# A change to a kernel

A Trainium2 kernel in raw Bass. Each change is traced through the code before it is run; then its result is given, and at the end why.

## The inputs

From the reference program:

~~~python
D_MODEL = 1024
BATCH = 1
SEQ = 256
DEPTH = 1
N_MIXERS = 2
RMS_EPS = 1e-5
SSD_EXPAND = 2
SSD_D_INNER = SSD_EXPAND * D_MODEL
SSD_HEADDIM = 64
SSD_N_HEADS = SSD_D_INNER // SSD_HEADDIM
SSD_N_GROUPS = 4
SSD_HEADS_PER_GROUP = SSD_N_HEADS // SSD_N_GROUPS
SSD_D_STATE = 128
SSD_D_CONV = 4
SSD_CHUNK = 128
SSD_GN = SSD_N_GROUPS * SSD_D_STATE
SSD_CONV_DIM = SSD_D_INNER + 2 * SSD_GN
SSD_IN_DIM = SSD_D_INNER + SSD_CONV_DIM + SSD_N_HEADS
DA_HEAD_DIM = 64
DA_N_HEADS = D_MODEL // (2 * DA_HEAD_DIM)
DA_Q_BLOCK = 128
MEM_LEN = 256
XA_N_HEADS = 4
XA_HEAD_DIM = D_MODEL // XA_N_HEADS
N_EXPERTS = 32
TOP_K = 4
D_FF = D_MODEL
SWIGLU_LIMIT = 7.0
SWIGLU_ALPHA = 1.702
MOE_BLOCK = 256
N_SSD_LAYERS = (DEPTH + N_MIXERS - 1) // N_MIXERS
N_DA_LAYERS = DEPTH // N_MIXERS
kernel_name = 'hybrid_ssd_diffattn_memxattn_moe'
~~~

The reference program's inputs, by name, type and shape:

~~~text
x: float32 [1, 256, 1024]
mem: float32 [1, 256, 1024]
mixer_norm: float32 [1, 1024]
xattn_norm: float32 [1, 1024]
mem_norm: float32 [1, 1024]
ffn_norm: float32 [1, 1024]
ssd_w_in: float32 [1, 1024, 5152]
ssd_conv_w: float32 [1, 4, 3072]
ssd_conv_b: float32 [1, 3072]
ssd_dt_bias: float32 [1, 32]
ssd_a_log: float32 [1, 32]
ssd_d: float32 [1, 32]
ssd_norm: float32 [1, 2048]
ssd_w_out: float32 [1, 2048, 1024]
da_w_qkv: float32 [0, 1024, 3072]
da_lambda_q1: float32 [0, 64]
da_lambda_k1: float32 [0, 64]
da_lambda_q2: float32 [0, 64]
da_lambda_k2: float32 [0, 64]
da_subln: float32 [0, 128]
da_w_o: float32 [0, 1024, 1024]
xa_w_q: float32 [1, 1024, 1024]
xa_w_kv: float32 [1, 1024, 2048]
xa_w_o: float32 [1, 1024, 1024]
moe_w_router: float32 [1, 1024, 32]
moe_b_router: float32 [1, 32]
moe_w_gate_up: float32 [1, 32, 1024, 2048]
moe_b_gate_up: float32 [1, 32, 2048]
moe_w_down: float32 [1, 32, 1024, 1024]
moe_b_down: float32 [1, 32, 1024]
final_norm: float32 [1024]
~~~

## The kernel

This version passes the check below. Parts that the changes do not touch are left out, as marked.

~~~python
from contextlib import ExitStack
import concourse.bass as bass
from concourse import mybir
F32 = mybir.dt.float32
F32R = mybir.dt.float32r
I32 = mybir.dt.int32
U32 = mybir.dt.uint32
ALU = mybir.AluOpType
ACT = mybir.ActivationFunctionType
AX_X = mybir.AxisListType.X
ds = bass.ds
P = 128
SEQ = 256
TC = SEQ // P
D = 1024
# ... lines 16 to 21 left out
NE, TOPK = 32, 4
SLOTS = 64
CHUNKS = SEQ // SLOTS
NCOL = NE * CHUNKS
DUMMY = NCOL
PAIRS = NE // 2
MAX_EXTRA = TOPK * SEQ // (SLOTS + 1)
# ... lines 29 to 31 left out
WP = 4096
EP = 2048
GP, DP = 4, 2
GR = 4
GJ = 2 * GP // GR
# ... lines 37 to 42 stand in the diff
          d_skip, ssd_norm, w_out, xa_w_q, xa_w_kv, xa_w_o, w_router, b_router, w_gate_up, b_gate_up,
          w_down, b_down, final_norm, out):
    with ExitStack() as ctx:
        def sb(name, shape, dt=F32):
            return ctx.enter_context(nc.sbuf_tensor(name, shape, dt))
        def sem(name):
            return ctx.enter_context(nc.semaphore(name))
# ... lines 50 to 58 left out
        def part(base, first, end, r=None, **sizes):
            v = base[:, first:end]
            return v.rearrange(r, **sizes) if r else v
# ... lines 62 to 66 left out
        odd_ring = nc.alloc_sbuf_tensor_at("odd_ring", [P, GP * WP], F32, offset=wring_at + 8 * WP)
# ... lines 68 to 102 left out
        g_ffn = part(sq, 0, D)
# ... lines 104 to 113 left out
        scatT = part(wring, 6144, 6400)
# ... lines 115 to 117 left out
        xn = part(wring, 0, 2048, r="p (t n) -> p t n", t=TC)
        gus = part(wring, 2048, 3072)
        gu = part(wring, 3072, 4096, r="p (a j h s) -> p a j h s", a=2, j=4, h=2)
        yg = part(wring, 2048, 4096, r="p (t n) -> p t n", t=TC)
        ysb = sb("ysb", [P, 512])
        state = ysb
        cst = sb("cst", [P, 4, P])
# ... lines 125 to 130 stand in the diff
        wrt = sb("wrt", [P, KD, NE])
        parT = sb("parT", [P, 168])
        convw_c, convb_c, g_mix, g_xa, g_mem, g_ssd, g_rt = 0, 96, 120, 128, 136, 144, 160
        bguT = sb("bguT", [P, NE * 16])
# ... lines 135 to 138 left out
        nrm = sb("nrm", [P, 6, 2])
        rst = sb("rst", [P, 6, 2])
# ... lines 141 to 152 left out
        mask4 = sb("mask4", [P, TC, NCOL])
        gate = sb("gate", [P, TC, NE])
# ... lines 155 to 158 left out
        nacx = mask4
# ... lines 160 to 164 left out
        col = sb("col", [P, 3])
        cnt = sb("cnt", [P, 3])
        pick = sb("pick", [P, 16])
        lst = sb("lst", [1, 48])
        lst_i = sb("lst_i", [1, 48], I32)
        ps_all = ctx.enter_context(nc.psum_tensor("ps", [P, 8 * 512], F32))
        ps = [ps_all[:, 512 * b:512 * (b + 1)] for b in range(8)]
        sums = ps_all[:, 4 * 512:8 * 512].rearrange("p (t n c) -> p t n c", n=2, t=TC)
        ld_x = [sem(f"ld_x{t}") for t in range(TC)]
        (ld_mem, ld_rows, ld_small, ld_bg, ld_g, ld_bdn, ld_wdt, ld_wrt, cst_step, cst_done) = (
            sem(n) for n in ("ld_mem", "ld_rows", "ld_small", "ld_bg", "ld_g", "ld_bdn", "ld_wdt",
                             "ld_wrt", "cst_step", "cst_done"))
        w_first = sem("w_first")
        w_ready = [sem(f"w_ready{s}") for s in range(3)]
        g_ready = [sem(f"g_ready{s}") for s in range(2 * GP)]
        d_ready = [sem(f"d_ready{s}") for s in range(DP)]
        dl_ready = [sem(f"dl_ready{s}") for s in range(4 * DP)]
        (par_ps, par_sb, std, normed, nt_ps, nt_dve, nt_act, dt_ps, dt_e, dt_s, da_ok, ac_ps,
         u_ps, conv_done, silu_done, z_ps, z_done, xs_ps, xs_done, bt_ps, bt_sb, dec_in, dec_ok) = (
            sem(n) for n in ("par_ps", "par_sb", "std", "normed", "nt_ps", "nt_dve",
# ... lines 185 to 187 left out
        acx_ok, rall_ok, l_ok = sem("acx_ok"), sem("rall_ok"), sem("l_ok")
        (prep_ps, cb_ok, exp_ok, mt_ok, main_ps, st_ok, xde_ok, y_read, u_ok, ssu_ok, kv_ps,
         kv_sb, stdu, un_ok, ut_ps, ut_hi, ut_lo, wo_ps, h_ok) = (
            sem(n) for n in ("prep_ps", "cb_ok", "exp_ok", "mt_ok", "main_ps", "st_ok",
                             "xde_ok", "y_read", "u_ok", "ssu_ok", "kv_ps", "kv_sb", "stdu", "un_ok", "ut_ps",
                             "ut_hi", "ut_lo", "wo_ps", "h_ok"))
        (q_ps, q_sb, sc_ps, nmax, pexp, pn_ok, pT_ps, pT_sb, pv_ps, pv_sb) = (
            sem(n) for n in ("q_ps", "q_sb", "sc_ps", "nmax", "pexp", "pn_ok", "pT_ps", "pT_sb", "pv_ps",
                             "pv_sb"))
        (rt_ps, lmax, rexp, mask_ok, gate_ok, rank_ps, cnt_ps, val_ok, pos_ps, pick_ok, lst_ps, lst_ok) = (
            sem(n) for n in ("rt_ps", "lmax", "rexp", "mask_ok", "gate_ok", "rank_ps", "cnt_ps", "val_ok",
                             "pos_ps", "pick_ok", "lst_ps", "lst_ok"))
        ld_gf, wh_ok, wl_ok, xz_hi, oh_ok = (
            sem(n) for n in ("ld_gf", "wh_ok", "wl_ok", "xz_hi", "oh_ok"))
        tap_ok = sem("tap_ok")
        dtT_ps, dtT_sb = sem("dtT_ps"), sem("dtT_sb")
        wo_half, gu_part = sem("wo_half"), sem("gu_part")
        hT_ps, hT_act, hT_dve, wrt_ok, lgT_ok, lg_ps, mask4_ok, first_ps, lim_ok = (
# ... lines 206 to 211 stand in the diff
        (hot_ok, gath_a, gath_b, xsa_ok, xsb_ok, gu_used, gus_act, gus_dve, t_ps, gate_b, up_b, sg_ok, act_ok, dn_used, y_ok,
         scat_ok, st_ps, sT_ok, fin_ps, stdf, o_ok, ld_out) = (
            sem(n) for n in ("hot_ok", "gath_a", "gath_b", "xsa_ok", "xsb_ok", "gu_used", "gus_act", "gus_dve", "t_ps", "gate_b",
                             "up_b", "sg_ok", "act_ok", "dn_used", "y_ok", "scat_ok", "st_ps", "sT_ok", "fin_ps",
# ... lines 216 to 275 left out
        def gu_slot(n):
            if n < GP:
                return slot(n)
            return part(odd_ring, WP * (n - GP), WP * (n - GP + 1))
        def gu_w(n):
            return gu_slot(n).rearrange("p (k n) -> p k n", k=2)
        def dn_w(s):
            return slot(GP + s).rearrange("p (k n) -> p k n", k=4)
        def dn_last(n):
            return gu_slot(n).rearrange("p (k n) -> p k n", k=4)
        def gu_group(odd, j):
            base = part(odd_ring, 0, GP * WP) if odd else part(ring, 0, GP * WP)
            return base[:, GS * WP * j:GS * WP * (j + 1)].rearrange("p (k n) -> p k n", k=GR)
        gu_rows = w_gate_up.rearrange("e (j p k) n -> e j p k n", p=P, k=GR)
        def gu_dram(e, s, k0, k1):
            return gu_rows[e, s // GS, :, 2 * (s % GS) + k0:2 * (s % GS) + k1, :]
# ... lines 292 to 294 left out
        def load_gate_up(sp, e, odd, s):
            n = GP * odd + s
            sp.dma_start(gu_w(n), gu_dram(e, s, 0, 2)).then_inc(g_ready[n], 16)
        def load_down(sp, e, s):
            sp.dma_start(dn_w(s), dn_dram(e, 4 * s, 4 * s + 4)).then_inc(d_ready[s], 16)
        def load_down_whole(sp, e):
            whole = part(ring, GP * WP, (GP + DP) * WP).rearrange("p (k n) -> p k n", k=KD)
            sp.dma_start(whole, dn_dram(e, 0, KD)).then_inc(d_ready[0], 16)
        def load_gate_up_row(sp, e, odd, s, kk):
            n = GP * odd + s
            sp.dma_start(gu_w(n)[:, kk:kk + 1, :], gu_dram(e, s, kk, kk + 1)).then_inc(g_ready[n], 16)
        def load_down_rows(sp, e, s, half):
            rows = slice(2 * half, 2 * half + 2)
# ... lines 308 to 318 stand in the diff
        @block.sync
        def _(sp):
            for t in range(TC):
                sp.dma_start(h[:, t, :], x[P * t:P * (t + 1), :]).then_inc(ld_x[t], 16)
# ... lines 323 to 351 left out
            sp.dma_start(g_ffn, ffn_norm.partition_broadcast(P)).then_inc(ld_g, 16)
# ... lines 353 to 364 left out
            sp.wait_ge(normed, 2 * 3 + TC)
# ... lines 366 to 369 left out
            for a in range(2):
                sp.wait_ge(gu_part, a + 1)
                sp.dma_start(gu_w(0)[:, 0:1, 1024 * a:1024 * (a + 1)],
                             gu_dram(2, 0, 0, 1)[:, :, 1024 * a:1024 * (a + 1)]).then_inc(g_ready[0], 16)
            for s in range(GP):
                if s:
                    sp.wait_ge(gu_part, s + 2)
                    load_gate_up_row(sp, 2, 0, s, 0)
# ... lines 378 to 385 stand in the diff
                for j in groups:
                    sp.wait_ge(gu_used, 2 * GP * i + (GP * (c - 2) + GS * (j + 1)))
                    load_gate_up_group(sp, e, c % 2, j)
# ... lines 389 to 410 stand in the diff
                sp.wait_ge(gu_used, GP * (NE - 2) + n + 1)
                for half in range(2):
                    k0 = 4 * (n % DP) + 2 * half
                    sp.dma_start(dn_last(n)[:, 2 * half:2 * half + 2, :],
                                 dn_dram(NE - 2 + n // DP, k0, k0 + 2)).then_inc(dl_ready[2 * n + half], 16)
            sp.wait_ge(lst_ok, 1)
            extra = sp.value_load(lst_i[0:1, 32:33], min_val=0, max_val=MAX_EXTRA)
            with sp.If(extra > 0):
                sp.wait_ge(dn_used, DP * NE)
                with sp.Fori(0, EXTRA_PAIRS, 1) as q:
                    for c in range(2):
                        e = sp.value_load(lst_i[0:1, ds(2 * q + (16 + c), 1)], min_val=0, max_val=NE - 1)
                        reload_gate_up(e, q, NE + c)
                        reload_down(e, q, NE + c)
# ... lines 425 to 431 left out
        def _(pool):
# ... lines 433 to 438 left out
            nc.gpsimd.memset(ident, 0.0)
            settle(nc.gpsimd.memset(cst[:, 1:4, :], 1.0))
            nc.gpsimd.affine_select(out=ident, in_=ident, compare_op=ALU.not_equal, fill=1.0, base=0,
# ... lines 442 to 444 left out
            settle(nc.gpsimd.affine_select(out=stri, in_=stri, compare_op=ALU.is_gt, fill=0.0, base=0,
                                           pattern=[[1, P]], channel_multiplier=-1))
            settle(nc.gpsimd.iota(iota_i[:, :], pattern=[[0, 2], [1, SLOTS]], base=1, channel_multiplier=0))
            for chunk in range(CHUNKS):
                r = slice(NE * chunk, NE * (chunk + 1))
                settle(nc.gpsimd.iota(col_i[r, 0:1], pattern=[[0, 1]], base=NE * chunk - DUMMY, channel_multiplier=1))
                settle(nc.gpsimd.iota(col_i[r, 1:2], pattern=[[0, 1]], base=0, channel_multiplier=1))
                least = SLOTS * chunk if chunk else 2 * SEQ
                settle(nc.gpsimd.iota(col_i[r, 2:3], pattern=[[0, 1]], base=least, channel_multiplier=0))
            nc.gpsimd.tensor_copy(iota[:, :], iota_i[:, :])
            nc.gpsimd.tensor_copy(col[:, :], col_i[:, :]).then_inc(cst_done, 1)
            pool.wait_ge(acx_ok, 1)
            pool.wait_ge(z_ps, 6)
            for c in range(TC):
# ... lines 459 to 464 stand in the diff
            def take(n):
                pe.wait_ge(w_ready[wslot_of(n)], 16 * wloads(n))
                return wpiece(n)
            pe.wait_ge(cst_step, 1)
            for _ in range(WARM):
                mm(ps[0][:, 0:P], ones, ones, start=True, stop=True)
            pe.wait_ge(cst_step, 2)
            def parameters(t):
                pe.wait_ge(ld_rows, 112)
                tr(ps[7][:, 0:120], rows_a[0:120, :], ident[0:120, 0:120])
                tr(ps[7][:, 128:176], rows_b[0:48, :], ident[0:48, 0:48]).then_inc(par_ps, 1)
            def norm_transposes(n, src, bank0=0, filler=None):
                for t in range(TC):
                    pe.wait_ge(normed, 2 * n + t + 1)
                    for b in range(4):
                        for k in (2 * b, 2 * b + 1):
                            at_ = (k % 2) * SEQ + t * P
                            last = tr(ps[bank0 + b][:, at_:at_ + P], src[:, t, k * P:(k + 1) * P], ident)
# ... lines 483 to 490 left out
            def dt_and_biases():
                pe.wait_ge(ld_wdt, 16)
                for half in range(2):
                    for j in range(4):
                        last = mm(ps[4][HEADS * j:HEADS * (j + 1), 0:SEQ], wdt[:, 4 * half + j, :],
# ... lines 496 to 498 left out
                for n in range(8):
                    last = tr(ps[5][:, 2 * NE * n:2 * NE * (n + 1)],
# ... lines 501 to 791 left out
            mm(ps[1][:, 0:NE], stri, mask[:, 0, :], start=True, stop=True)
            mm(ps[1][:, NE:2 * NE], stri, mask[:, 1, :], start=True, stop=False)
            mm(ps[1][:, NE:2 * NE], ones, mask[:, 0, :], start=False, stop=True).then_inc(rank_ps, 1)
            keep_warm(0, 2)
            pe.wait_ge(sums_ok, 1)
            G_BANK, D_BANK = 3, 2
            def first_gather(half, ms):
                for m in ms:
                    k = 4 * (m % 2) + 2 * (m // 2) + half
                    for t in range(TC):
                        last = mm(ps[(D_BANK, G_BANK)[half]][:, P * m:P * (m + 1)], xn[:, t, P * k:P * (k + 1)],
# ... lines 803 to 805 left out
            def gather_half(i, pair, half):
                if half == 0:
                    pe.wait_ge(hot_ok, i + (pair + 1))
                else:
                    pe.wait_ge(xsa_ok, i + (pair + 1))
                for m in range(4):
                    k = 4 * (m % 2) + 2 * (m // 2) + half
                    for t in range(TC):
                        last = mm(ps[G_BANK][:, P * m:P * (m + 1)], xn[:, t, P * k:P * (k + 1)],
                                  onehot[:, t, :, :], start=t == 0, stop=t == TC - 1)
                last.then_inc((gath_a, gath_b)[half], 1)
            def scatter_transpose(i, c):
                pe.wait_ge(scat_ok, 2 * i + c)
                for t in range(TC):
                    last = tr(ps[D_BANK][:, P * t:P * (t + 1)], scat[:, t, :], ident)
                last.then_inc(st_ps, 1)
            def gate_up(i, c, expert, first=False):
                for s in range(GP):
# ... lines 824 to 830 stand in the diff
                        for a in range(2):
                            for half in range(2):
                                dealt = w[:, kk, 1024 * a:1024 * (a + 1)].rearrange("p (q h j) -> p h q j", h=2, j=4)
                                last = mm(ps[a][SLOTS * half:SLOTS * (half + 1), :].rearrange("p (q j) -> p q j", j=4),
                                          xs[:, m, c % 2, :], dealt[:, half, :, :], start=s + kk == 0, stop=s + kk == GP)
                            if first and kk == 0 and (s == 0 or a == 1):
                                last.then_inc(gu_part, 1)
                        if first and s == 1 and kk == 0:
                            first_gather(1, (2, 3))
                    last.then_inc(gu_used, 1)
            def transposes(i, c):
                pe.wait_ge(gus_act, 2 * i + (c + 1))
                pe.wait_ge(gus_dve, 2 * i + (c + 1))
                for a in range(2):
                    for j in range(4):
                        c0 = 512 * a + P * j
                        last = tr(ps[a][:, P * j:P * (j + 1)], gus[:, c0:c0 + P], ident)
                    last.then_inc(t_ps, 1)
            def down(i, c):
                pe.wait_ge(act_ok, 2 * i + (c + 1))
                pe.wait_ge(sT_ok, 2 * i + (c + 1))
                for s in range(DP):
                    pe.wait_ge(d_ready[s], (0 if s else 32 * i) + 16 * d_loads(s, c))
                    w = dn_w(s)
                    for kk in range(4):
                        k = 4 * s + kk
                        for half in range(2):
                            last = mm(ps[D_BANK][SLOTS * half:SLOTS * (half + 1), :], act[:, k, :],
                                      w[:, kk, 512 * half:512 * (half + 1)], start=k == 0, stop=k == KD - 1)
                    last.then_inc(dn_used, 1)
            def scatter(i, c, rows=scatT):
                pe.wait_ge(y_ok, 2 * i + (c + 1))
                for t in range(TC):
                    for half in range(2):
                        r = slice(SLOTS * half, SLOTS * (half + 1))
                        last = mm(ps[4 + 2 * t + half][:, :], rows[r, P * t:P * (t + 1)], ysb[r, :], start=False,
                                  stop=True, skip_group_check=True)
                return last
# ... lines 869 to 880 left out
            def last_experts(i):
                scatter_transpose(i, 1)
                pe.wait_ge(gate_b, 2 * i + 1)
                pe.wait_ge(up_b, 2 * i + 1)
                gate_up(i, 1, NE - 1)
                pe.wait_ge(act_ok, 2 * i + 1)
                pe.wait_ge(sT_ok, 2 * i + 1)
                last_down(0, D_BANK, act, (0,))
                transposes(i, 1)
                pe.wait_ge(scat_ok, 2 * i + 2)
                for t in range(TC):
                    last = tr(ps[G_BANK][:, P * t:P * (t + 1)], scat[:, t, :], ident)
                last.then_inc(st_ps, 1)
                last_down(0, D_BANK, act, (1, 2, 3))
                pe.wait_ge(sT_ok, 2 * i + 2)
                pe.wait_ge(act_ok, 2 * i + 2)
                last_down(1, G_BANK, act_last, (0, 1))
# ... lines 898 to 953 stand in the diff
                    gather_half(q, PAIRS, 0)
                    gather_half(q, PAIRS, 1)
                    for c in (NE, NE + 1):
                        pe.wait_ge(gate_b, 2 * q + c)
                        pe.wait_ge(up_b, 2 * q + c)
                        gate_up(q, c, c)
                        transposes(q, c)
                        scatter_transpose(q, c + 1)
                        down(q, c)
                        scatter(q, c)
                tr(ps[0][:, 0:P], ident, ident).then_inc(extra_ps, 1)
        @block.scalar
        def _(act_):
            def fn(out_, in_, func, **kw):
                return nc.scalar.activation(out_, in_, func, **kw)
# ... lines 969 to 972 left out
            def norm_stats(n, src, junk):
                for t in range(TC):
# ... lines 975 to 978 left out
                    fn(junk[:, t, :], src[:, t, :], ACT.Square, accum_out=nrm[:, n, t:t + 1])
                    act_.drain()
                    fn(nrm[:, n, t:t + 1], nrm[:, n, t:t + 1], ACT.Sqrt, bias=eps[:, 0:1],
                       scale=1.0 / D).then_inc(std, 1)
# ... lines 983 to 985 left out
            def first_rows():
                for k in (2, 3, 6, 7):
                    act_.wait_ge(nt_ps, k // 2 + 1)
                    fn(xT[:, k, :], ps[2 + k // 2][:, SEQ * (k % 2):SEQ * (k % 2 + 1)], ACT.Copy,
                       scale=parT[:, g_mix + k:g_mix + k + 1]).then_inc(nt_act, 1)
            def w_hi(n, half):
# ... lines 992 to 997 left out
                fn(hi, raw_, ACT.Copy).then_inc(wh_ok, 1)
# ... lines 999 to 1005 left out
            fn(xz[0], xT[:, :, :], ACT.Copy).then_inc(xz_hi, 1)
# ... lines 1007 to 1059 left out
            fn(btok, ps[7][:, :].rearrange("p (g n) -> p g n", g=GROUPS), ACT.Copy).then_inc(bt_sb, 1)
# ... lines 1061 to 1067 left out
            def state_out(i):
                if i % 2 == 0:
                    act_.wait_ge(main_ps, i + 1)
                    fn(state[:, :], ps[6][:, :], ACT.Copy).then_inc(st_ok, 1)
            def kv_out(i):
                act_.wait_ge(kv_ps, i + 1)
                src = ps[KV_BANK[i]][:, :]
                if i < 4:
                    fn(kT[:, 2 * i:2 * i + 2, :], src.rearrange("p (m s) -> p m s", m=2),
                       ACT.Copy).then_inc(kv_sb, 1)
                else:
                    n = (i - 4) // 2
                    fn(vv[:, i % 2, 512 * n:512 * (n + 1)], src, ACT.Copy).then_inc(kv_sb, 1)
# ... lines 1081 to 1146 left out
            for hd in range(XH):
                act_.wait_ge(pv_ps, hd + 1)
                fn(xo[hd // 2][0][:, 2 * (hd % 2):2 * (hd % 2) + 2, :], ps[hd][:, :].rearrange("p (m s) -> p m s", m=2),
                   ACT.Copy).then_inc(oh_ok, 1)
            w_hi(W_O + 1, 0)
            w_hi(W_O + 1, 1)
            def first_out(half):
                act_.wait_ge((first_ps, gath_b)[half], 1)
                fn(xs[:, 4 * half:4 * half + 4, :, :].rearrange("p m j c -> p (m j c)"), ps[2 + half][:, :],
                   ACT.Copy).then_inc((xsa_ok, xsb_ok)[half], 1)
            def tokens_out(i, pair, half):
                act_.wait_ge((gath_a, gath_b)[half], i + (pair + half))
                fn(xs[:, 4 * half:4 * half + 4, :, :].rearrange("p m j c -> p (m j c)"), ps[3][:, :],
                   ACT.Copy).then_inc((xsa_ok, xsb_ok)[half], 1)
            def scatter_out(i, c):
                act_.wait_ge(st_ps, 2 * i + c)
                fn(scatT[:, :], ps[2][:, 0:SEQ], ACT.Copy).then_inc(sT_ok, 1)
            def gate_out(i, c):
                act_.wait_ge(gu_used, 2 * GP * i + GP * (c + 1))
                fn(gus[:, 0:512].rearrange("p (j q) -> p j q", j=4), ps[0][:, :].rearrange("p (q j) -> p j q", j=4),
                   ACT.Copy).then_inc(gus_act, 1)
# ... lines 1168 to 1170 left out
            def down_out(i, c):
                act_.wait_ge(dn_used, 2 * DP * i + DP * (c + 1))
                fn(ysb[:, :], ps[2][:, :], ACT.Copy).then_inc(y_ok, 1)
            def hT_out(t):
                act_.wait_ge(hT_ps, 2 * t + 1)
                fn(xr[:, 0:4, P * t:P * (t + 1)], ps[2 * t][:, :].rearrange("p (k s) -> p k s", k=4),
                   ACT.Copy).then_inc(hT_act, 1)
            def sum_in(n, t):
                return fn(ps[4 + 2 * t + n][:, :], h[:, t, 512 * n:512 * (n + 1)], ACT.Copy)
# ... lines 1180 to 1183 left out
            fn(xn[:, 1, 0:512], h[:, 1, 0:512], ACT.Square, accum_out=nrm[:, 5, 0:1])
            act_.drain()
            fn(nrm[:, 5, 1:2], nrm[:, 5, 0:1], ACT.Identity, bias=eps[:, 0:1], scale=1.0 / D)
            sum_in(0, 1)
            act_.wait_ge(h_ok, 7)
            fn(xn[:, 0, :], h[:, 0, :], ACT.Square, accum_out=nrm[:, 3, 0:1])
            act_.drain()
            fn(nrm[:, 3, 0:1], nrm[:, 3, 0:1], ACT.Sqrt, bias=eps[:, 0:1], scale=1.0 / D).then_inc(std, 1)
# ... lines 1192 to 1195 left out
            fn(xn[:, 1, 512:1024], h[:, 1, 512:1024], ACT.Square, accum_out=nrm[:, 3, 1:2])
            act_.drain()
            fn(nrm[:, 3, 1:2], nrm[:, 3, 1:2], ACT.Sqrt, bias=nrm[:, 5, 1:2], scale=1.0 / D).then_inc(std, 1)
            sum_in(1, 1).then_inc(sums_ok, 1)
            act_.wait_ge(rt_ps, 1)
            fn(lgT, ps[0][:, 0:SEQ], ACT.Copy).then_inc(lgT_ok, 1)
            act_.wait_ge(lmax, 1)
            for t in range(TC):
                last = fn(gate[:, t, :], lg[:, t, :], ACT.Exp, bias=gsum[:, t, 0:1])
            last.then_inc(rexp, 1)
            first_out(0)
# ... lines 1207 to 1214 stand in the diff
                down_out(i, c - 1)
                sigmoid(i, c)
                if gathers:
                    tokens_out(i, 1, 1)
# ... lines 1219 to 1229 stand in the diff
                act_.wait_ge(dn_used, 2 * DP * i + DP * (c + 1))
                fn(ysb[:, :], ps[bank][:, :], ACT.Copy).then_inc(y_ok, 1)
            scatter_out(PAIRS - 1, 1)
            gate_out(PAIRS - 1, 1)
            act_.wait_ge(st_ps, NE)
            fn(scatT_last[:, :], ps[3][:, 0:SEQ], ACT.Copy).then_inc(sT_ok, 1)
            sigmoid(PAIRS - 1, 1)
            last_down_out(PAIRS - 1, 0, 2)
            last_down_out(PAIRS - 1, 1, 3)
            with act_.If(extra > 0):
                with act_.Fori(0, EXTRA_PAIRS, 1) as q:
                    tokens_out(q, PAIRS, 0)
                    tokens_out(q, PAIRS, 1)
# ... lines 1243 to 1250 left out
            for t in range(TC):
                if t:
                    act_.wait_ge(yg_ok, 1)
                fn(xn[:, t, :].rearrange("p (n c) -> p n c", n=2), sums[:, t, :, :], ACT.Square,
                   accum_out=nrm[:, 4 + t, 0:1]).then_inc(fsum, 1)
                act_.drain()
                fn(rst[:, 4, t:t + 1], nrm[:, 4 + t, 0:1], ACT.Sqrt, bias=eps[:, 0:1],
                   scale=1.0 / D).then_inc(stdf, 1)
            act_.wait_ge(r_ok, 1)
            fn(h[:, 1, 512:1024], yg[:, 1, 512:1024], ACT.Copy, scale=rst[:, 5, 1:2]).then_inc(o_last, 1)
        @block.vector
        def _(dve):
            v = nc.vector
            def norm_chunk(n, t, dst, src, gains=None):
                dve.wait_ge(std, 2 * n + t + 1)
# ... lines 1266 to 1268 left out
            def norm_apply(n, t, dst, src, gains):
                if gains is None:
                    v.tensor_scalar(dst[:, t, :], src[:, t, :], rst[:, n, t:t + 1], None,
                                    ALU.mult).then_inc(normed, 1)
                else:
                    v.scalar_tensor_tensor(out=dst[:, t, :].rearrange("q (k p) -> q k p", k=GR),
                                           in0=src[:, t, :].rearrange("q (p k) -> q k p", k=GR), scalar=rst[:, n, t:t + 1],
                                           in1=gains.rearrange("q (p k) -> q k p", k=GR), op0=ALU.mult,
                                           op1=ALU.mult).then_inc(normed, 1)
            def first_rows():
                for k in (0, 1, 4, 5):
                    dve.wait_ge(nt_ps, k // 2 + 1)
                    v.tensor_scalar(xT[:, k, :], ps[2 + k // 2][:, SEQ * (k % 2):SEQ * (k % 2 + 1)],
                                    parT[:, g_mix + k:g_mix + k + 1], None, ALU.mult).then_inc(nt_dve, 1)
# ... lines 1283 to 1323 left out
            v.tensor_copy(dtT, ps[4][:, 0:SEQ]).then_inc(dtT_sb, 1)
# ... lines 1325 to 1386 left out
            def group_row(i):
                g, c = i // 2, i % 2
                v.tensor_scalar(lrow[:, i % 2, :], nacx[:, c, :], ingrp[:, g:g + 1], None, ALU.mult).then_inc(l_ok, 1)
# ... lines 1390 to 1405 left out
            for n in range(8):
# ... lines 1407 to 1416 left out
                v.tensor_tensor(by_head(yb[:, t, cs]), by_head(ps[4 + t][:, :]), spread(small[:, 2, hs]),
                                ALU.mult).then_inc(xs_done, 1)
            w_lo(KV_PIECE[0], 1)
            def decays(i):
                g, c = i // 2, i % 2
                dve.wait_ge(prep_ps, i + 1)
                v.tensor_tensor(cbm[:, i % 2, :], ps[4][:, 0:P], tri, ALU.mult).then_inc(cb_ok, 1)
                if i + 2 < 2 * GROUPS:
                    group_row(i + 2)
            def state_rows(g):
# ... lines 1427 to 1429 left out
                v.tensor_tensor(by_head(xde), by_head(xd[:, 0, gs]), spread(dec[:, 0, hs]),
                                ALU.mult).then_inc(xde_ok, 1)
            def weigh(i):
                dve.wait_ge(exp_ok, i + 1)
                dve.wait_ge(cb_ok, i + 1)
                v.scalar_tensor_tensor(out=mt[:, i % 2, :, :], in0=mt[:, i % 2, :, :], scalar=1.0,
                                       in1=cbm[:, i % 2, :].unsqueeze(1).to_broadcast([P, HPG, P]), op0=ALU.min,
                                       op1=ALU.mult).then_inc(mt_ok, 1)
# ... lines 1438 to 1441 left out
            for i in range(2 * GROUPS):
# ... lines 1443 to 1455 left out
                v.tensor_tensor(yb[:, c, gs], yb[:, c, gs], ps[5][:, :], ALU.add).then_inc(y_read, 1)
# ... lines 1457 to 1460 left out
                v.tensor_tensor(yb[:, c, gs], yb[:, c, gs], zs[:, c, gs], ALU.mult).then_inc(u_ok, 1)
# ... lines 1462 to 1468 left out
            def u_norm(i):
                g, c = i // 2, i % 2
                gs = slice(GW_ * g, GW_ * (g + 1))
                v.tensor_scalar(yb[:, c, gs], yb[:, c, gs], rsu[:, i:i + 1], None, ALU.mult).then_inc(un_ok, 1)
# ... lines 1473 to 1495 left out
            def add_out(first, t, step=1):
                for n in range(2):
                    dve.wait_ge(wo_ps, first + (2 * t + n if step == 1 else t + step * n))
                    r = h[:, t, 512 * n:512 * (n + 1)]
                    v.tensor_tensor(r, r, ps[4 + 2 * n + t][:, :], ALU.add).then_inc(h_ok, 1)
# ... lines 1501 to 1524 left out
            for hd in range(XH):
                dve.wait_ge(pexp, hd + 1)
                v.reciprocal(att[:, 2, 2 * hd:2 * hd + 2], att[:, 1, 2 * hd:2 * hd + 2])
                dve.drain()
                for t in range(TC):
                    n = 2 * hd + t
                    v.tensor_scalar(pr[:, t, hd, :], pr[:, t, hd, :], att[:, 2, n:n + 1], None,
                                    ALU.mult).then_inc(pn_ok, 1)
# ... lines 1533 to 1545 left out
            v.tensor_tensor(wrt[:, :, :], wrt[:, :, :], parT[:, g_rt:g_rt + KD].unsqueeze(2).to_broadcast([P, KD, NE]),
                            ALU.mult).then_inc(wrt_ok, 1)
            v.memset(rank[:, :, NCOL:NCOL + 4], -1.0)
            dve.wait_ge(ld_g, 16)
# ... lines 1550 to 1553 left out
            def add_part(n, t):
                dve.wait_ge(wo_ps, 7 + 2 * n + t)
                r = h[:, t, 512 * n:512 * (n + 1)]
                v.tensor_tensor(r, r, ps[4 + 2 * t + n][:, :], ALU.add).then_inc(h_ok, 1)
            add_part(0, 0)
            add_part(0, 1)
            add_part(1, 0)
            add_part(1, 1)
            hT_out(0)
# ... lines 1563 to 1569 stand in the diff
                v.scalar_tensor_tensor(out=lg[:, t, :], in0=ps[2][:, NE * t:NE * (t + 1)], scalar=rst[:, 3, t:t + 1],
                                       in1=b_rt[:, :], op0=ALU.mult, op1=ALU.add)
            dve.drain()
            for t in range(TC):
                v.max(mx8[:, t, :], lg[:, t, :])
            dve.drain()
            v.tensor_scalar(gsum[:, :, 0], mx8[:, :, 0], -1.0, None, ALU.mult).then_inc(lmax, 1)
            v.memset(mx8[:, :, TOPK:8], 3e38)
            dve.drain()
            for t in range(TC):
# ... lines 1580 to 1587 stand in the diff
            dve.drain()
            v.tensor_tensor(onehot[:, :, :, :], iota[:, 0:SLOTS].unsqueeze(1).unsqueeze(1).to_broadcast([P, TC, 2, SLOTS]),
                            rank[:, :, 0:2].unsqueeze(3).to_broadcast([P, TC, 2, SLOTS]),
                            ALU.is_equal).then_inc(hot_ok, 1)
            dve.drain()
            dve.wait_ge(rexp, 1)
            v.tensor_tensor(gate[:, :, :], gate[:, :, :], mask[:, :, :], ALU.mult)
            dve.drain()
            v.tensor_reduce(gsum[:, :, 1], gate[:, :, :], AX_X, ALU.add)
            dve.drain()
            v.reciprocal(gsum[:, :, 0], gsum[:, :, 1])
# ... lines 1599 to 1604 left out
            def scatter_rows(column, expert):
                for t in range(TC):
                    last = v.tensor_scalar(scat[:, t, :], iota[:, :], rank[:, t, ds(column, 1)],
                                           gate[:, t, ds(expert, 1)], ALU.is_equal, ALU.mult)
                last.then_inc(scat_ok, 1)
            def up_out(i, c):
                dve.wait_ge(gu_used, 2 * GP * i + GP * (c + 1))
                v.tensor_copy(gus[:, 512:1024].rearrange("p (j q) -> p j q", j=4),
                              ps[1][:, :].rearrange("p (q j) -> p j q", j=4)).then_inc(gus_dve, 1)
            def swiglu(i, c, expert, out=act):
                b4 = bguT[:, ds(expert * 16, 16)].rearrange("p (a h j) -> p a j h", a=2, h=2)
                for a in range(2):
                    dve.wait_ge(t_ps, 4 * i + (2 * c + a + 1))
                    v.tensor_tensor(gu[:, a, :, :, :], ps[a][:, :].rearrange("p (j h s) -> p j h s", j=4, h=2),
                                    b4[:, a, :, :].unsqueeze(3).to_broadcast([P, 4, 2, SLOTS]),
                                    ALU.add).then_inc((gate_b, up_b)[a], 1)
# ... lines 1621 to 1624 left out
                v.scalar_tensor_tensor(out=gu[:, 1, :, :, :], in0=gu[:, 1, :, :, :], scalar=1.0,
                                       in1=gu[:, 0, :, :, :], op0=ALU.add, op1=ALU.mult)
                dve.drain()
                dve.wait_ge(sg_ok, 2 * i + (c + 1))
                v.tensor_tensor(out[:, :, :].rearrange("p (h j) s -> p j h s", h=2), gu[:, 1, :, :, :],
                                sg[:, :, :, :], ALU.mult).then_inc(act_ok, 1)
            v.tensor_tensor(gate[:, :, :], gate[:, :, :], gsum[:, :, 0].unsqueeze(2).to_broadcast([P, TC, NE]),
                            ALU.mult).then_inc(gate_ok, 1)
            dve.drain()
            scatter_rows(0, 0)
            for t in range(TC):
                last = v.tensor_copy(mask4[:, t, :].rearrange("p (c e) -> p c e", e=NE),
                                     mask[:, t, :].unsqueeze(1).to_broadcast([P, CHUNKS, NE]))
            last.then_inc(mask4_ok, 1)
            for chunk in range(1, CHUNKS):
                v.tensor_scalar(rank[:, :, NE * chunk:NE * (chunk + 1)], rank[:, :, 0:NE], -1.0 * SLOTS * chunk, None,
# ... lines 1641 to 1647 stand in the diff
                    one_hot(1, 2 * i + 3).then_inc(hot_ok, 1)
# ... lines 1649 to 1675 stand in the diff
            with dve.If(extra > 0):
                with dve.Fori(0, EXTRA_PAIRS, 1) as q:
                    columns = [dve.value_load(lst_i[0:1, ds(2 * q + j, 1)], min_val=0, max_val=DUMMY)
                               for j in range(2)]
                    dve.wait_ge(gath_b, q + PAIRS)
                    one_hot(0, columns[0])
                    one_hot(1, columns[1]).then_inc(hot_ok, 1)
                    for j in range(2):
                        c = NE + j
                        expert = dve.value_load(lst_i[0:1, ds(2 * q + (16 + j), 1)], min_val=0, max_val=NE - 1)
                        dve.wait_ge(st_ps, 2 * q + c)
                        scatter_rows(columns[j], expert)
                        up_out(q, c)
                        swiglu(q, c, expert)
# ... lines 1690 to 1692 left out
            for t in (1, 0):
                if t == 0:
                    dve.wait_ge(fsum, 1)
                v.tensor_tensor(yg[:, t, :].rearrange("p (n c) -> p n c", n=2), sums[:, t, :, :],
                                g_fin.rearrange("p (n c) -> p n c", n=2), ALU.mult).then_inc(yg_ok, 1)
            for t in range(TC):
                dve.wait_ge(stdf, t + 1)
                r = v.reciprocal(rst[:, 5, t:t + 1], rst[:, 4, t:t + 1])
# ... lines 1701 to 1703 left out
                for n in range(2 - t):
                    v.tensor_scalar(h[:, t, 512 * n:512 * (n + 1)], yg[:, t, 512 * n:512 * (n + 1)],
                                    rst[:, 5, t:t + 1], None, ALU.mult).then_inc(o_ok, 1)
# ... lines 1707 to 1726 left out
~~~

## The check

Each version is built for the chip and then run in the instruction-level simulator with its race detector on. The run must end, and the outputs must be finite and agree with the reference within bounds. A version can fail by a data race, a semaphore race, a deadlock, NaN or inf, wrong values, a read of memory that it has not written, or a refusal by the build. The simulator fills memory that was never written with NaN and refuses most reads of bytes that still belong to an earlier tile. The race detector takes semaphore waits and drains, with what follows from them, as order. Queue order serves between TensorE's matmuls and transposes, except in the row-tile case below; on another engine it does not order a compute instruction's write after an earlier compute instruction's read, whatever the distance. It also counts as data races, when nothing orders them, two engines on one PSUM bank and 32-partition quadrant, reads included; two matmuls from different row tiles of one tiling mode into one bank and quadrant; and two Pool instructions in which different Q7 cores both read or both write the same 16 partitions, the cores being counted from each operand's start partition. A wait on an engine's compute instruction covers its earlier compute instructions. Most reads of SBUF or PSUM bytes last written under another tensor's name are refused, padding included.

## Change 1, to the kernel above

~~~diff
--- before.py
+++ after.py
@@ -37,6 +37,8 @@
 GS = GR // 2
 RSLOTS = 8
 MIDDLE = 8
+BY_PIECES = (3, 4, 25, 28, 31)
+AHEAD = ((0, 4), (23, 3), (24, 2), (26, 1), (27, 0))
 HSLOTS = 4
 WARM = 17
 def build(nc, x, mem, mixer_norm, xattn_norm, mem_norm, ffn_norm, w_in, conv_w, conv_b, dt_bias, a_log,
@@ -125,6 +127,7 @@
         ident, tri, stri, ones = (cst[:, n, :] for n in range(4))
         wdt_f, wdt_at = big("wdt", KD * HEADS)
         wdt = part(wdt_f, 0, KD * HEADS, r="p (k h) -> p k h", k=KD)
+        gateT = part(wdt_f, 0, SEQ)
         lrow = nc.alloc_sbuf_tensor_at("lrow", [P, TC, P], F32R, offset=wdt_at)
         by8 = sb("by8", [P, HPG])
         ingrp = sb("ingrp", [P, GROUPS])
@@ -206,6 +209,7 @@
             sem(n) for n in ("hT_ps", "hT_act", "hT_dve", "wrt_ok", "lgT_ok", "lg_ps", "mask4_ok", "first_ps",
                              "lim_ok"))
         wq_ok = sem("wq_ok")
+        rst_ok = sem("rst_ok")
         sums_ok, extra_ps = sem("sums_ok"), sem("extra_ps")
         r_ok, o_last, yg_ok, fsum = sem("r_ok"), sem("o_last"), sem("yg_ok"), sem("fsum")
         hot_first, gT_ps, gT_ok = sem("hot_first"), sem("gT_ps"), sem("gT_ok")
@@ -308,11 +312,16 @@
             sp.dma_start(dn_w(s)[:, rows, :], dn_dram(e, 4 * s + 2 * half, 4 * s + 2 * half + 2)).then_inc(d_ready[s], 16)
         def load_gate_up_group(sp, e, odd, j):
             sp.dma_start(gu_group(odd, j), gu_rows[e, j, :, :, :]).then_inc(g_ready[GP * odd + GS * j], 16)
-        def g_loads(n, c):
-            extra = (0 if n == GP + 1 else 1) if n >= GP else 0 if c < 2 else 1 if n else 2
-            if n % GS == 0:
-                return c // 2 + 1 + extra
-            return min(c // 2, 1) + 1 + extra + (1 if n >= GP and c >= NE - 1 else 0)
+        def transfers(n, e):
+            if e % 2 != n // GP:
+                return 0
+            if e == 1:
+                return 1 if n == GP + 1 else 2
+            if e == 2:
+                return 2 if n else 3
+            return 1 if e == 0 or e in BY_PIECES or n % GS == 0 else 0
+        def g_loads(n, e):
+            return sum(transfers(n, x) for x in range(e + 1))
         def d_loads(s, c):
             return 1 if s else (c + 1 if c < NE else c - 1) + 1
         block = ctx.enter_context(nc.Block())
@@ -378,8 +387,8 @@
                 sp.wait_ge(gu_used, s + 1)
                 load_gate_up_row(sp, 2, 0, s, 1)
             sp.dma_start(bdn[0:NE, :], b_down).then_inc(ld_bdn, 16)
-            def reload_pieces(e):
-                for s in range(GP):
+            def reload_pieces(e, pieces_):
+                for s in pieces_:
                     sp.wait_ge(gu_used, GP * (e - 2) + s + 1)
                     load_gate_up(sp, e, e % 2, s)
             def reload_gate_up(e, i, c, groups=range(GJ)):
@@ -389,22 +398,16 @@
             def reload_down(e, i, c):
                 sp.wait_ge(dn_used, 2 * DP * i + DP * c)
                 load_down_whole(sp, e)
-            reload_pieces(3)
-            reload_down(1, 0, 1)
-            reload_gate_up(4, 0, 4)
-            reload_down(2, 0, 2)
-            with sp.Fori(1, PAIRS - 4, 1) as i:
-                for c in (1, 2):
-                    reload_gate_up(2 * i + (c + 2), i, c + 2)
-                    reload_down(2 * i + c, i, c)
-            reload_gate_up(NE - 5, 0, NE - 5, range(0, GJ // 2))
-            reload_down(NE - 7, 0, NE - 7)
-            reload_gate_up(NE - 5, 0, NE - 5, range(GJ // 2, GJ))
-            for e in range(NE - 6, NE - 3):
-                reload_down(e, 0, e)
-                reload_gate_up(e + 2, 0, e + 2)
-            reload_down(NE - 3, 0, NE - 3)
-            reload_pieces(NE - 1)
+            for c in range(1, NE - 2):
+                e = c + 2
+                ahead = [n for first, n in AHEAD if c >= first][-1]
+                for part_, s0, s1 in ((0, 0, ahead), (1, ahead, GP)):
+                    if part_:
+                        reload_down(c, 0, c)
+                    if e in BY_PIECES:
+                        reload_pieces(e, range(s0, s1))
+                    else:
+                        reload_gate_up(e, 0, e, range(s0 // GS, s1 // GS))
             sp.wait_ge(cnt_ps, 1)
             sp.dma_start(g_fin, final_norm.partition_broadcast(P)).then_inc(ld_gf, 16)
             for n in range(2 * DP):
@@ -459,6 +462,14 @@
                 nc.gpsimd.tensor_tensor(rall[:, c, :, :], by8[:, :].unsqueeze(2).to_broadcast([P, HPG, P]),
                                         acx[:, c, :].unsqueeze(1).to_broadcast([P, HPG, P]),
                                         ALU.mult).then_inc(rall_ok, 1)
+            pool.wait_ge(ld_g, 16)
+            pool.wait_ge(std, 2 * 3 + TC)
+            nc.gpsimd.tensor_tensor(xn[:, 1, :].rearrange("q (k p) -> q k p", k=GR),
+                                    h[:, 1, :].rearrange("q (p k) -> q k p", k=GR),
+                                    g_ffn.rearrange("q (p k) -> q k p", k=GR), ALU.mult)
+            pool.drain()
+            pool.wait_ge(rst_ok, 1)
+            nc.gpsimd.tensor_scalar(xn[:, 1, :], xn[:, 1, :], rst[:, 3, 1:2], None, ALU.mult).then_inc(normed, 1)
         @block.tensor
         def _(pe):
             mm, tr = nc.tensor.matmul, nc.tensor.transpose
@@ -824,7 +835,8 @@
                     if s % 2 == 0:
                         pe.wait_ge((xsa_ok, xsb_ok)[s // 2], i + (c // 2 + 1))
                     n = GP * (c % 2) + s
-                    pe.wait_ge(g_ready[n], 16 * i + 16 * g_loads(n, c) if n % GS == 0 else 16 * g_loads(n, expert))
+                    pe.wait_ge(g_ready[n], 16 * i + 16 * (g_loads(n, expert) - (expert - c) // 2) if n % GS == 0 else
+                               16 * g_loads(n, expert))
                     w = gu_w(n)
                     for kk in range(2):
                         m = 4 * (s // 2) + 2 * kk + s % 2
@@ -898,56 +910,72 @@
                 scatter(i, 0)
                 last_down(1, G_BANK, act_last, (2, 3))
                 scatter(i, 1, scatT_last).then_inc(fin_ps, 1)
-            def regular(i, c, expert, gathers=True):
-                scatter_transpose(i, c)
-                pe.wait_ge(gate_b, 2 * i + c)
-                pe.wait_ge(up_b, 2 * i + c)
-                gate_up(i, c, expert)
-                if gathers:
-                    gather_half(i, 1, 0)
-                down(i, c - 1)
-                transposes(i, c)
-                scatter(i, c - 1)
-                if gathers:
-                    gather_half(i, 1, 1)
-            def biases_and_list():
+            def turn_gate():
                 pe.wait_ge(gate_ok, 1)
                 for t in range(TC):
-                    last = tr(ps[D_BANK][0:NE, P * t:P * (t + 1)], gate[:, t, :], ident)
+                    last = tr(ps[G_BANK][0:NE, P * t:P * (t + 1)], gate[:, t, :], ident)
                 last.then_inc(gT_ps, 1)
+            def biases_and_counts():
                 pe.wait_ge(gT_ok, 1)
                 pe.wait_ge(ld_bdn, 16)
                 for n in range(2):
                     for t in range(TC):
-                        mm(ps[4 + 2 * t + n][:, :], scatT[0:NE, P * t:P * (t + 1)],
+                        mm(ps[4 + 2 * t + n][:, :], gateT[0:NE, P * t:P * (t + 1)],
                            bdn[0:NE, 512 * n:512 * (n + 1)], start=False, stop=True, skip_group_check=True)
                 pe.wait_ge(mask4_ok, 1)
                 for t in range(TC):
-                    last = mm(ps[D_BANK][:, 256:257], mask4[:, t, :], ones[:, 0:1], start=t == 0, stop=t == TC - 1)
+                    last = mm(ps[G_BANK][:, 256:257], mask4[:, t, :], ones[:, 0:1], start=t == 0, stop=t == TC - 1)
                 last.then_inc(cnt_ps, 1)
+            def places():
                 pe.wait_ge(val_ok, 1)
-                mm(ps[D_BANK][:, 258:259], stri, cnt[:, 0:1], start=True, stop=True).then_inc(pos_ps, 1)
+                mm(ps[G_BANK][:, 258:259], stri, cnt[:, 0:1], start=True, stop=True).then_inc(pos_ps, 1)
+            def overflow_list():
                 pe.wait_ge(pick_ok, 1)
-                mm(ps[D_BANK][0:1, 272:288], col[:, 0:1], pick[:, :], start=True, stop=True)
-                mm(ps[D_BANK][0:1, 288:304], col[:, 1:2], pick[:, :], start=True, stop=True)
-                mm(ps[D_BANK][0:1, 304:305], cnt[:, 0:1], ones[:, 0:1], start=True, stop=True).then_inc(lst_ps, 1)
-                pe.wait_ge(lst_ok, 1)
+                mm(ps[G_BANK][0:1, 272:288], col[:, 0:1], pick[:, :], start=True, stop=True)
+                mm(ps[G_BANK][0:1, 288:304], col[:, 1:2], pick[:, :], start=True, stop=True)
+                mm(ps[G_BANK][0:1, 304:305], cnt[:, 0:1], ones[:, 0:1], start=True, stop=True).then_inc(lst_ps, 1)
+            def regular(i, c, expert, gathers=True, lists=False):
+                scatter_transpose(i, c)
+                if lists:
+                    turn_gate()
+                pe.wait_ge(gate_b, 2 * i + c)
+                pe.wait_ge(up_b, 2 * i + c)
+                gate_up(i, c, expert)
+                if lists:
+                    biases_and_counts()
+                if gathers:
+                    gather_half(i, 1, 0)
+                down(i, c - 1)
+                if lists:
+                    places()
+                transposes(i, c)
+                scatter(i, c - 1)
+                if lists:
+                    overflow_list()
+                if gathers:
+                    gather_half(i, 1, 1)
             pe.wait_ge(hot_ok, 1)
             pe.wait_ge(normed, 2 * 3 + TC)
             first_gather(0, (0, 1, 2, 3))
             first_gather(1, (0, 1))
             gate_up(0, 0, 0, True)
             transposes(0, 0)
-            regular(0, 1, 1)
-            regular(0, 2, 2, False)
-            with pe.Fori(1, MIDDLE, 1) as i:
-                regular(i, 1, 3)
-                regular(i, 2, 4, False)
-            biases_and_list()
+            for i in range(0, 2):
+                regular(i, 1, 2 * i + 1)
+                regular(i, 2, 2 * i + 2, False)
+            with pe.Fori(2, MIDDLE, 1) as i:
+                regular(i, 1, 5)
+                regular(i, 2, 6, False)
+            regular(MIDDLE, 1, 2 * MIDDLE + 1)
+            regular(MIDDLE, 2, 2 * MIDDLE + 2, False, True)
+            pe.wait_ge(lst_ok, 1)
             extra = pe.value_load(lst_i[0:1, 32:33], min_val=0, max_val=MAX_EXTRA)
-            with pe.Fori(MIDDLE, PAIRS - 1, 1) as i:
-                regular(i, 1, 3)
-                regular(i, 2, 4, False)
+            with pe.Fori(MIDDLE + 1, 12, 1) as i:
+                regular(i, 1, 2 * MIDDLE + 3)
+                regular(i, 2, 2 * MIDDLE + 4, False)
+            for i in range(12, PAIRS - 1):
+                regular(i, 1, 2 * i + 1)
+                regular(i, 2, 2 * i + 2, False)
             last_experts(PAIRS - 1)
             with pe.If(extra > 0):
                 with pe.Fori(0, EXTRA_PAIRS, 1) as q:
@@ -1207,8 +1235,11 @@
             first_out(1)
             gate_out(0, 0)
             sigmoid(0, 0)
-            def regular(i, c, gathers=True):
+            def regular(i, c, gathers=True, lists=False):
                 scatter_out(i, c)
+                if lists:
+                    act_.wait_ge(gT_ps, 1)
+                    fn(gateT[0:NE, :], ps[3][0:NE, 0:SEQ], ACT.Copy).then_inc(gT_ok, 1)
                 gate_out(i, c)
                 if gathers:
                     tokens_out(i, 1, 0)
@@ -1219,11 +1250,11 @@
             with act_.Fori(0, MIDDLE, 1) as i:
                 regular(i, 1)
                 regular(i, 2, False)
-            act_.wait_ge(gT_ps, 1)
-            fn(scatT[0:NE, :], ps[2][0:NE, 0:SEQ], ACT.Copy).then_inc(gT_ok, 1)
+            regular(MIDDLE, 1)
+            regular(MIDDLE, 2, False, True)
             act_.wait_ge(lst_ok, 1)
             extra = act_.value_load(lst_i[0:1, 32:33], min_val=0, max_val=MAX_EXTRA)
-            with act_.Fori(MIDDLE, PAIRS - 1, 1) as i:
+            with act_.Fori(MIDDLE + 1, PAIRS - 1, 1) as i:
                 regular(i, 1)
                 regular(i, 2, False)
             def last_down_out(i, c, bank):
@@ -1563,7 +1594,7 @@
             hT_out(1)
             norm_chunk(3, 0, xn, h, g_ffn)
             dve.wait_ge(std, 2 * 3 + TC)
-            v.reciprocal(rst[:, 3, 1:2], nrm[:, 3, 1:2])
+            v.reciprocal(rst[:, 3, 1:2], nrm[:, 3, 1:2]).then_inc(rst_ok, 1)
             dve.drain()
             dve.wait_ge(lg_ps, 1)
             for t in range(TC):
@@ -1580,8 +1611,6 @@
                 v.match_replace(rest[:, t, :], mx8[:, t, :], lg[:, t, :], -3e38)
             dve.drain()
             v.tensor_tensor(mask[:, :, :], rest, lg[:, :, :], ALU.not_equal).then_inc(mask_ok, 1)
-            norm_apply(3, 1, xn, h, g_ffn)
-            dve.drain()
             dve.wait_ge(rank_ps, 1)
             v.scalar_tensor_tensor(out=rank[:, :, 0:NE], in0=ps[1][:, 0:2 * NE].rearrange("p (t n) -> p t n", t=TC),
                                    scalar=1.0, in1=mask[:, :, :], op0=ALU.add, op1=ALU.mult)
@@ -1641,7 +1670,7 @@
                                 ALU.add)
             up_out(0, 0)
             swiglu(0, 0, 0)
-            def regular(i, c, gathers=True, out=act):
+            def regular(i, c, gathers=True, out=act, lists=False):
                 if gathers:
                     dve.wait_ge(gath_b, i + 1)
                     one_hot(0, 2 * i + 2)
@@ -1649,27 +1678,33 @@
                 dve.wait_ge(st_ps, 2 * i + c)
                 scatter_rows(2 * i + c, 2 * i + c)
                 up_out(i, c)
+                if lists:
+                    overflow_places()
                 swiglu(i, c, 2 * i + c, out)
-            def overflow_list():
+                if lists:
+                    overflow_list()
+            def overflow_places():
                 dve.wait_ge(cnt_ps, 1)
-                v.tensor_tensor(cnt[:, 0:1], ps[2][:, 256:257], col[:, 2:3], ALU.is_gt).then_inc(val_ok, 1)
+                v.tensor_tensor(cnt[:, 0:1], ps[3][:, 256:257], col[:, 2:3], ALU.is_gt).then_inc(val_ok, 1)
                 dve.wait_ge(pos_ps, 1)
-                v.tensor_copy(cnt[:, 1:2], ps[2][:, 258:259])
+                v.tensor_copy(cnt[:, 1:2], ps[3][:, 258:259])
                 dve.drain()
                 v.tensor_scalar(pick[:, :], iota0[:, 0:16], cnt[:, 1:2], cnt[:, 0:1], ALU.is_equal,
                                 ALU.mult).then_inc(pick_ok, 1)
+            def overflow_list():
                 dve.wait_ge(lst_ps, 1)
-                v.tensor_scalar(lst[0:1, 0:16], ps[2][0:1, 272:288], float(DUMMY), None, ALU.add)
-                v.tensor_copy(lst[0:1, 16:33], ps[2][0:1, 288:305])
+                v.tensor_scalar(lst[0:1, 0:16], ps[3][0:1, 272:288], float(DUMMY), None, ALU.add)
+                v.tensor_copy(lst[0:1, 16:33], ps[3][0:1, 288:305])
                 dve.drain()
                 v.tensor_copy(lst_i[0:1, 0:33], lst[0:1, 0:33]).then_inc(lst_ok, 1)
             with dve.Fori(0, MIDDLE, 1) as i:
                 regular(i, 1)
                 regular(i, 2, False)
-            overflow_list()
+            regular(MIDDLE, 1)
+            regular(MIDDLE, 2, False, lists=True)
             dve.wait_ge(lst_ok, 1)
             extra = dve.value_load(lst_i[0:1, 32:33], min_val=0, max_val=MAX_EXTRA)
-            with dve.Fori(MIDDLE, PAIRS - 1, 1) as i:
+            with dve.Fori(MIDDLE + 1, PAIRS - 1, 1) as i:
                 regular(i, 1)
                 regular(i, 2, False)
             regular(PAIRS - 1, 1, False, act_last)
~~~

### Trace

1. Hunks in order.
- Constants `BY_PIECES` and `AHEAD` added.
- `gateT`, 256 columns of `wdt_f`, beside the alias `lrow`.
- New semaphore `rst_ok`.
- `g_loads` rewritten over `transfers(n, e)`; it counts `g_ready[0..7]`.
- `reload_pieces` takes a slot list.
- SP's reload order becomes one unrolled loop, c = 1..29.
- Pool gains two instructions that make `xn[:, 1, :]` and increment `normed`.
- `gate_up` changes its `g_ready` wait.
- PE: bias, count and list work moves into `regular(MIDDLE, 2, ..., lists=True)`, from bank 2 to bank 3; the loops are split at 2, 8, 9 and 12.
- ACT: the `gateT` copy now reads `ps[3]`, and the loops are split.
- DVE: `rst_ok` increment, `norm_apply(3, 1)` and its drain removed, list work split into `overflow_places` and `overflow_list`.

2. `gateT`: KD * HEADS = 8 * 32 = 256 columns, equal to SEQ. ACT writes partitions 0:32 under the `wdt` name and PE reads `gateT[0:NE, ...]` after `pe.wait_ge(gT_ok, 1)`. The last writer before the read is therefore `wdt`, not `lrow`. What `big` does is left out. Nothing printed is wrong here.

3. Transfers against issued loads. Expert 2: two half rows plus row 1 on slot 0 make 3, and the other slots get 2; `return 2 if n else 3` agrees. Expert 0 gives 1 per slot. Experts 3..31 come from e = c + 2: pieces put 1 on each slot, groups put 1 on even n only, as the last return says. For expert 1 the initial loads are left out; the old formula gave n=4: 0+1+1=2 and n=5: 0+1+0=1, and the new one gives the same.

4. PE's wait in loops. Trip i=2 of `regular(i, 1, 5)` waits 16*2 + 16*(g_loads(n,5) - 2), which is g_loads(n,5). Trip i=7, expert 15, is five more, and each odd expert adds one on n=4 and n=6. From i=9, with expert 19, (19-1)//2 = 9. The last expert, 31 at i=15, has (31-1)//2 = 15. For odd n the static count holds in a loop because experts 5..16 and 19..24 contain no by-pieces expert; 25, 28 and 31 are in unrolled code. In the extra pass, expert = c = 32 gives 16q + 16*g_loads(n,32), and each reload adds one. The counts agree.

5. Can SP's new order deadlock? At c=1, the load of expert 3 needs gate-up of expert 1, then down 1 needs `dn_used` 2. At c=23, pieces 0..2 of expert 25, down 23, piece 3. At c=27, ahead is 0: down 27 needs `dn_used` 54, which is down(26), and PE runs that after gate-up 27; then expert 29 is loaded. PE needs down 27 after gate-up 28, and expert 28 was loaded at c=26. At c=29, down 29 precedes the pieces of 31. Every wait is met by earlier PE work, so there is no cycle.

6. Pool's `xn[:, 1, :]`. ACT uses the same bytes as Square junk, and its last Sqrt gives `std` 8. Pool has `pool.wait_ge(std, 2 * 3 + TC)`, so the junk writes are behind it. `g_ffn` is covered by `ld_g`. The second instruction reads the first's result after `pool.drain()`, on the same partitions, so each Q7 core stays in its own slice. The scalar `rst[:, 3, 1:2]` is covered by `rst_ok`. All operands are SBUF, which suits GpSimd, an engine that the Trainium skill's PSUM page bars from PSUM.

7. `normed` now has two incrementing engines. DVE's seventh increment, in `norm_chunk(3, 0)`, stands before the reciprocal that raises `rst_ok`; Pool's eighth follows that wait. The order is fixed, and SP and PE wait for 8.

8. The removed drain stood between the write of `mask` and `in1=mask[:, :, :]`. Now `dve.wait_ge(rank_ps, 1)` stands there. PE's rank matmuls read `mask`; the line where PE waits for `mask_ok` is left out, but with it `rank_ps` implies that `mask` has landed.

9. Bank 3 in the listing step. G_BANK = 3 holds the output of each `gather_half`: it writes `ps[G_BANK][:, P * m:P * (m + 1)]`, and ACT's `tokens_out` reads `ps[3][:, :]`, all 512 columns and all partitions, then raises `xsa_ok` or `xsb_ok`. Is the last such read finished before `turn_gate` writes bank 3?

PE's sequence, i = 8:
- `regular(8, 1, 17)` ends with `gather_half(8, 1, 1)`, raising `gath_b` to 10 (1 from `first_gather`, one per pair for 0..8).
- `regular(8, 2, 18, False, True)` opens with `scatter_transpose(8, 2)`: `pe.wait_ge(scat_ok, 18)`, and writes into bank 2.
- `turn_gate()`: `pe.wait_ge(gate_ok, 1)`, then `tr(ps[G_BANK][0:NE, P * t:P * (t + 1)], gate[:, t, :], ident)`, into partitions 0..31, columns 0..255 of bank 3.

ACT's sequence: `regular(8, 1)` has `tokens_out(8, 1, 1)` last, with `act_.wait_ge(gath_b, 10)`. That read can begin only when the gather has completed, which is when PE is free to go on to the two transposes of `scatter_transpose` and those of `turn_gate`.

10. Does any wait of PE close this? `gate_ok` is raised once, before the first `scatter_rows(0, 0)`, so it has long been met. `scat_ok` 18 is one for `scatter_rows(0, 0)` plus one per regular through (8, 1); its last increment is DVE's `scatter_rows(17, 17)`, which follows only `gath_b` 9 and `st_ps` 17. Neither needs ACT's read of gather 10. PE's last `y_ok` wait, in `scatter(8, 0)`, covers `down_out(8, 0)`, which stands before `sigmoid` and `tokens_out(8, 1, 1)` on ACT. `xsa_ok` was waited for in `gather_half(8, 1, 1)`, which is the previous half.

The waits that would cover the read come later: `xsb_ok` inside `gate_up(8, 2, 18)` at s = 2, for 8 + 2 = 10. That is after `turn_gate`. The `gate_b` and `up_b` waits are also after it and come from DVE. So nothing orders ACT's read against PE's write.

11. Consequence. PE writes bank 3, quadrant 0 while ACT reads that quadrant of the same bank. The Trainium skill's PSUM page says that two engines on one bank and quadrant collide and that the hardware does not arbitrate, so semaphores must guard by bank and quadrant. It is also a plain write after read: tokens for expert pair 9 could be replaced by gate values on partitions 0..31. Semaphore order between the engines is missing on every run, since the code path is unconditional.

12. The remaining bank 3 uses. ACT's `gateT` copy waits `gT_ps`, and the counts follow `gT_ok`. `places` and `overflow_list` alternate with DVE by `val_ok`, `pos_ps`, `pick_ok` and `lst_ps`. The next gather, in regular(9, 1), comes after `pe.wait_ge(lst_ok, 1)`. For deadlock: DVE's `overflow_places` needs `cnt_ps`, raised after gate-up 18, and `pos_ps`, raised after down(17); down 17 needs `act_ok` from the previous `swiglu`, already issued. No cycle appears.

13. Weighing: loads, waits, Pool's norm and the list chain hold. The certain fault is `turn_gate` writing bank 3 with ACT's `tokens_out(8, 1, 1)` unordered against it. Wrong values could follow from the same overlap, but the race detector should meet the unordered pair first. The forecast is a data race on PSUM bank 3.

Verdict before the run: it fails with a data race (chance of passing: 4 in 100).

### Result

The version failed with a data race.

~~~text
PsumBankConflict: PSUM bank conflict (core 0): Activation READ(ps) and the earlier PE WRITE(ps) both use PSUM bank 3, partitions 0-31, and nothing orders them: the earlier instruction is PE instruction #3075 and engine Activation is only synchronized with PE instructions through #3071.
Prior Instruction I-3381 :  PE Matmult out=[dt.float32@ps_set+1664:[[4096, 32], [1, 128]]] in=[dt.float32@cst_set:[[512, 128], [1, 128]], dt.float32@gate_set+32:[[64, 128], [1, 32]]] start_tensor_calc=True stop_tensor_calc=True is_transpose=True tile_size=(128, 32) tile_position=(0, 0)  update:S[gT_ps]++1
Current Instruction I-5044 : ACT Activation wait:S[gath_b]>=10 out=[dt.float32@wring_set+4608:[[12288, 128], [1, 512]]] in=[dt.float32@ps_set+1536:[[4096, 128], [1, 512]], 0, 1, 0] func=ActivationFunctionType.Copy  update:S[xsb_ok]++1
~~~

## Trying a fix

Step 10 found it: ACT's read I-5044, waiting `gath_b` >= 10, is `tokens_out(8, 1, 1)`; PE's #3075, which raises `gT_ps`, is a transpose of `turn_gate`. PE needs the wait `xsb_ok` >= MIDDLE + 2 = 10, which `gate_up` makes too late.

~~~diff
--- before.py
+++ after.py
@@ -913,4 +913,5 @@
             def turn_gate():
                 pe.wait_ge(gate_ok, 1)
+                pe.wait_ge(xsb_ok, MIDDLE + 2)
                 for t in range(TC):
                     last = tr(ps[G_BANK][0:NE, P * t:P * (t + 1)], gate[:, t, :], ident)
~~~

`first_out(1)` and nine `tokens_out(i, 1, 1)` calls make `xsb_ok` 10, so the bank's last gather is read before the transposes. That read needs only PE work already issued, so no cycle arises, and the next increment comes in pair 9. Later bank 3 uses are paired by semaphores. The first error may still hide another, in Pool's new `normed` order, the `wdt` alias or the reload counts, which rest partly on left-out lines. Chance of passing: 85 in 100.

The patched version passed the check.

The run confirms that ordering `turn_gate` behind ACT's last gather read clears the reported conflict, and the simulator's check found no other fault; the patched version was not run on a chip. The patch cures the fault and keeps the whole change. PE now holds the two gate transposes, and the first two slots of `gate_up` behind them, until that copy is done; `gate_up` waits for the copy anyway at s = 2. No other printed place shows the slip.

## Why change 1 failed

The rule that decides the case is in the message: two engines must not use one bank and 32-partition quadrant without order between them.

Before the change the transposes used `D_BANK`, after `scatter(7, 1)` had waited for `y_ok` 16, the last ACT read of bank 2.

A chip is exposed too, since nothing arbitrates: for accesses that overlap in time, the Trainium skill's PSUM page gives a collision error and wrong reads.

The trace in hindsight. Steps 9 and 10 decided it, and they hold.

Step 7 took the seventh `normed` increment inside `norm_chunk(3, 0)` from left-out lines without saying so; step 8 named its left-out `mask_ok` wait, and step 2 the left-out `big`. The patched version keeps the load counts, SP's new order, Pool's norm and the `gateT` alias, so under this check those doubts are settled for the code that ran. The extra pass runs only where `extra > 0`, and the value of `extra` is not printed, so the pass need not bear out step 4's counts for it.

To carry over. When an access moves to another PSUM bank, find the other engines' accesses to that bank and quadrant before and after the new place, and check that a chain of waits orders each of them with it. A wait that stands later in the same step does not order what comes before it.
